# A change to a kernel

A Trainium2 kernel in Tile for eight cores. Each change is traced through the code before it is run; then its result is given, and at the end why.

## The inputs

From the reference program:

~~~python
D_MODEL = 1024
BATCH = 1
SEQ = 256
DEPTH = 2
DEC_BATCH = 1
DEC_SEQ = 256
PAST_LEN = 128
GRID_W = 64
N_HEADS = 8
N_KV_HEADS = 2
HEAD_DIM = 64
ATTN_W = N_HEADS * HEAD_DIM
KV_W = N_KV_HEADS * HEAD_DIM
ROPE_THETA = 10000.0
Q_BLOCK = 128
POOL_WINDOWS = (2, 4, 8, 16)
POOL_GROUP = 64
POOL_W = POOL_GROUP * len(POOL_WINDOWS)
CONV_W = 256
CONV_K = 31
N_BRANCH = 3
PROJ_W = ATTN_W + 2 * KV_W + POOL_W + 2 * CONV_W + N_BRANCH * D_MODEL
D_FF = 2816
N_EXPERTS = 8
TOP_K = 2
D_FF_EXPERT = 1408
N_DENSE = (DEPTH + 1) // 2
N_MOE = DEPTH // 2
ALPHA = (2 * DEPTH) ** 0.25
BETA = (8 * DEPTH) ** -0.25
LN_EPS = 1e-5
RMS_EPS = 1e-6
kernel_name = "hybrid_gated_encoder_two_batches"
~~~

The reference program's inputs, by name, type and shape, before any split over the cores:

~~~text
x_prompt: bfloat16 [1, 256, 1024]
x_sample: bfloat16 [1, 256, 1024]
w_in: bfloat16 [2, 1024, 4608]
b_gate: bfloat16 [2, 3072]
q_norm_g: bfloat16 [2, 64]
k_norm_g: bfloat16 [2, 64]
w_attn_out: bfloat16 [2, 512, 1024]
w_pool_mix: bfloat16 [2, 4, 64, 64]
pool_scale: bfloat16 [2, 256]
w_pool_out: bfloat16 [2, 256, 1024]
w_dw: bfloat16 [2, 31, 256]
b_dw: bfloat16 [2, 256]
conv_ln_g: bfloat16 [2, 256]
conv_ln_b: bfloat16 [2, 256]
w_conv_out: bfloat16 [2, 256, 1024]
w_out: bfloat16 [2, 1024, 1024]
ln1_g: bfloat16 [2, 1024]
ln1_b: bfloat16 [2, 1024]
w_ff_gate: bfloat16 [1, 1024, 2816]
w_ff_up: bfloat16 [1, 1024, 2816]
w_ff_down: bfloat16 [1, 2816, 1024]
w_router: bfloat16 [1, 1024, 8]
b_router: bfloat16 [1, 8]
w_e_gate: bfloat16 [1, 8, 1024, 1408]
w_e_up: bfloat16 [1, 8, 1024, 1408]
w_e_down: bfloat16 [1, 8, 1408, 1024]
ln2_g: bfloat16 [2, 1024]
ln2_b: bfloat16 [2, 1024]
~~~

## The kernel

This version passes the check below. Parts that the changes do not touch are left out, as marked.

~~~python
import math
import numpy as np
import ml_dtypes
import concourse.bass as bass
from concourse import mybir
BF = mybir.dt.bfloat16
F32 = mybir.dt.float32
I32 = mybir.dt.int32
AF = mybir.ActivationFunctionType
ALU = mybir.AluOpType
AX = mybir.AxisListType
ALL = ("core_a", "core_b", "hbm")
# ... lines 13 to 23 left out
        "w_e_up": (None, ALL, None, None),
        "w_e_down": (None, ALL, None, None),
        "b_gate": (None, ALL),
    }
def _dump(tc, name, ap):
    pass
def _consts():
    ident = np.eye(128)
    c = np.zeros((128, 7, 128))
    c[:, 0] = ident
# ... lines 34 to 40 stand in the diff
    fc[:, 1] = ((np.arange(128)[:, None] % 64) == (np.arange(128)[None, :] % 64)) / 1024.0
    rope = np.zeros((8, 128, 3, 2, 64))
    n_freq = 16
    inv = 10000.0 ** (-np.arange(n_freq) / n_freq)
    def tab(pos):
        row = (pos // 64)[:, None] * inv
        col = (pos % 64)[:, None] * inv
        cos = np.concatenate([np.cos(row), np.cos(row), np.cos(col), np.cos(col)], 1)
        sin = np.concatenate([-np.sin(row), np.sin(row), -np.sin(col), np.sin(col)], 1)
        return cos, sin
    band = np.zeros((8, 128, 4, 64))
    edge = np.zeros((8, 128, 2))
    for r in range(8):
        t0 = 64 * (r % 4)
        cq, sq = tab(t0 + np.arange(64))
        rope[r, :64, 0, 0], rope[r, :64, 0, 1] = cq, sq
        rope[r, 64:, 0, 0], rope[r, 64:, 0, 1] = cq, sq
        for h in range(2):
            ck, sk = tab(128 * h + np.arange(128))
# ... lines 60 to 72 left out
    return c.astype(bf16), rope.astype(bf16), band.astype(np.float32), edge.astype(np.float32), fc
def kernel(tc, ins, outs):
    nc = tc.nc
    V, S, P, T, SP = nc.vector, nc.scalar, nc.gpsimd, nc.tensor, nc.sync
# ... lines 77 to 80 left out
    with (
        tc.sbuf_pool(name="cpool", bufs=1) as cp,
        tc.sbuf_pool(name="wpool", bufs=1) as wp,
        tc.sbuf_pool(name="xpool", bufs=2) as xp,
# ... lines 85 to 87 left out
    ):
        def psum(dt=F32, n=None):
            n = n or (512 if dt == F32 else 1024)
            return pp.tile([128, n], dt, name="ps", tag="ps")
# ... lines 92 to 94 left out
        S.activation(out=tdum[:], in_=aug[:], func=AF.Tanh)
        x0 = xp.tile([128, 10, 8, 64], BF, name="xg", tag="xg")
# ... lines 97 to 99 left out
        NR = 73
# ... lines 101 to 104 left out
        S.dma_start(out=cst[:], in_=cst_d[:, :, :])
# ... lines 106 to 116 left out
        ident, o1024, o256, ones, tri = (cst[:, i, :] for i in range(5))
        iota = cst[:, 5:7, :].rearrange("p a b -> p (a b)")
# ... lines 119 to 121 left out
        S.dma_start(out=rope[:], in_=rope_d[ds(pid, 1)].rearrange("o p a b c -> p (o a) b c"))
        S.dma_start(out=edge[:], in_=edge_d[ds(pid, 1)].rearrange("o p a -> p (o a)"))
        qkg = cp.tile([128, 2, 2, 64], BF, name="qkg")
        P.dma_start(out=qkg[:, 0], in_=ins["q_norm_g"].rearrange("l c -> (l c)").partition_broadcast(128).rearrange("p (l c) -> p l c", l=2))
        P.dma_start(out=qkg[:, 1], in_=ins["k_norm_g"].rearrange("l c -> (l c)").partition_broadcast(128).rearrange("p (l c) -> p l c", l=2))
        for i, nm in enumerate(("ln1_g", "ln1_b", "ln2_g", "ln2_b")):
            P.dma_start(out=prmL[8 * i:8 * i + 8, :, :], in_=ins[nm].rearrange("l (c p) -> c l p", p=128))
        P.dma_start(out=band[:], in_=band_d[ds(pid, 1)].rearrange("o p a b -> p (o a) b"))
        wr = cp.tile([128, 8, 8], BF, name="wr")
        br = cp.tile([1, 8], BF, name="br")
# ... lines 132 to 138 left out
        def after(inst, gate):
            if gate is not None:
                tc.add_manual_dep(inst.ins, gate.ins.name, DEP, reason="pace")
            return inst
# ... lines 143 to 188 left out
        hprm = cp.tile([128, 2, NR], F32, name="hprm")
        lnT = cp.tile([128, 2, 32], F32, name="lnT")
        def build_prm():
            for l in range(2):
                pt = psum(BF)
                T.transpose(out=pt[:, 0:NR], in_=prm[:, l, :], identity=ident[0:NR, 0:NR])
                V.tensor_copy(out=prmT[:, l, :], in_=pt[:, 0:NR])
                V.tensor_scalar(out=hprm[:, l, :], in0=prmT[:, l, :], scalar1=0.5, scalar2=None, op0=ALU.mult)
        def build_lnprm():
            pt = psum(BF)
            for l in range(2):
                T.transpose(out=pt[:, 32 * l:32 * l + 32], in_=prmL[:, l, :], identity=ident[0:32, 0:32])
            V.tensor_copy(out=lnT[:], in_=pt[:, 0:64].rearrange("p (l c) -> p l c", l=2))
        cdiag = {}
        mark = {}
        def build_diag(l, gate=None, part=None):
# ... lines 205 to 207 left out
            for i in (range(62) if part is None else range(21 * part, min(62, 21 * part + 21))):
                sc = prmT[:, l, 11 + i:12 + i]
                if l == 0 and i % 8 in (2, 5):
                    after(P.tensor_scalar(out=cd[:, i, :], in0=ident, scalar1=sc, scalar2=None, op0=ALU.mult), gate)
                elif i % 3 == 0:
                    after(S.activation(out=cd[:, i, :], in_=ident, func=AF.Copy, scale=sc), gate)
                else:
                    after(V.tensor_scalar(out=cd[:, i, :], in0=ident, scalar1=sc, scalar2=None, op0=ALU.mult), gate)
# ... lines 216 to 231 left out
        def rsqrt(v, n, tag):
            y = ap_.tile([128, n], F32, name="ny", tag=tag + "y")
            a = ap_.tile([128, n], F32, name="na", tag=tag + "a")
            V.tensor_scalar(out=y[:].bitcast(I32), in0=v.bitcast(I32), scalar1=-0.5, scalar2=1594949135.0, op0=ALU.mult, op1=ALU.add)
            V.tensor_tensor(out=a[:], in0=y[:], in1=y[:], op=ALU.mult)
            V.tensor_tensor(out=a[:], in0=a[:], in1=v, op=ALU.mult)
            V.scalar_tensor_tensor(out=a[:], in0=a[:], scalar=-(10.0 / 3) * RC ** 2, in1=a[:], op0=ALU.add, op1=ALU.mult)
            V.scalar_tensor_tensor(out=y[:], in0=a[:], scalar=5.0 * RC ** 4, in1=y[:], op0=ALU.add, op1=ALU.mult)
            return y
        def new_xg():
            xg = xp.tile([128, 10, 8, 64], BF, name="xg", tag="xg")
            return xg
        def exchange(items):
            outs_ = [d for d, _, _ in items]
            waits = []
# ... lines 247 to 253 stand in the diff
            return waits
        def allgather_x(xg, y):
            mark["ag0"], mark["ag1"] = exchange([
                (xg[:, 1:9, 4 * hf:4 * hf + 4, :].rearrange("p r k t -> p r (k t)"),
                 y[:, 4 * hf:4 * hf + 4, :].rearrange("p k t -> p (k t)"), "ag") for hf in range(2)])
        def layernorm(pieces, scale, xres, l, i, xg_next):
            zz = ap_.tile([128, 2, 8, 64], BF, name="zz", tag="zz")
            z32 = ap_.tile([128, 8, 64], F32, name="z32", tag="z32")
            goff = 16 * i
            for n, (c0, c1, psrc) in enumerate(pieces):
                V.scalar_tensor_tensor(out=z32[:, c0:c1, :], in0=psrc.rearrange("p (c t) -> p c t", t=64), scalar=scale / ALPHA,
                                       in1=xres[:, c0:c1, :], op0=ALU.mult, op1=ALU.add)
                if n == 0:
                    S.activation(out=zz[:, 0, c0:c1, :], in_=z32[:, c0:c1, :], func=AF.Copy)
                else:
                    V.tensor_copy(out=zz[:, 0, c0:c1, :], in_=z32[:, c0:c1, :])
                S.activation(out=zz[:, 1, c0:c1, :], in_=z32[:, c0:c1, :], func=AF.Square)
            st = psum()
            for c in range(8):
                smm = T.matmul(out=st[:, 0:128], lhsT=o1024, rhs=zz[:, :, c, :], start=(c == 0), stop=(c == 7))
            warm(4, smm)
            m2 = ap_.tile([128, 64], F32, name="m2", tag="m2")
            S.activation(out=m2[:], in_=st[:, 0:64], func=AF.Square)
            V.tensor_tensor(out=z32[:], in0=z32[:], in1=st[:, 0:64].unsqueeze(1).to_broadcast([128, 8, 64]), op=ALU.subtract)
            zg = ap_.tile([128, 8, 64], F32, name="zg", tag="t1")
            for hf in range(2):
                h4 = slice(4 * hf, 4 * hf + 4)
                P.tensor_tensor(out=zg[:, h4], in0=z32[:, h4], in1=lnT[:, l, goff + 4 * hf:goff + 4 * hf + 4].unsqueeze(2).to_broadcast([128, 4, 64]), op=ALU.mult)
            var = ap_.tile([128, 64], F32, name="var", tag="var")
            V.scalar_tensor_tensor(out=var[:], in0=st[:, 64:128], scalar=1e-5 / ALPHA ** 2, in1=m2[:], op0=ALU.add, op1=ALU.subtract)
            rs = rsqrt(var[:], 64, "ln")
            y1 = ap_.tile([128, 8, 64], F32, name="y1", tag="z32")
            y = xp.tile([128, 8, 64], BF, name="xo", tag="xo")
            y32 = xp.tile([128, 8, 64], F32, name="xo32", tag="xo32")
            b4 = lnT[:, l, goff + 8:goff + 16].unsqueeze(2).to_broadcast([128, 8, 64])
            for hf in range(2):
                h4 = slice(4 * hf, 4 * hf + 4)
                V.tensor_tensor(out=y1[:, h4], in0=zg[:, h4], in1=rs[:].unsqueeze(1).to_broadcast([128, 4, 64]), op=ALU.mult)
                V.tensor_tensor(out=y[:, h4], in0=y1[:, h4], in1=b4[:, h4], op=ALU.add)
# ... lines 293 to 295 left out
            V.tensor_tensor(out=y32[:], in0=y1[:], in1=b4, op=ALU.add)
            return y, y32
        def mixer(l, w, xg, xown, xres):
# ... lines 299 to 302 left out
            def q_proj():
                psq = psum()
                for k in range(8):
                    for g in range(2):
                        T.matmul(out=psq[g * 64:(g + 1) * 64, 0:256], lhsT=xown[:, k, :], rhs=w["wq"][:, k, g * 256:(g + 1) * 256], start=(k == 0), stop=(k == 7))
# ... lines 308 to 314 left out
                t2 = ap_.tile([128, 4, 64], F32, name="r2" + nm, tag="r2" + nm)
# ... lines 316 to 351 left out
            def k_chain():
                vv = ap_.tile([128, 2, 128], BF, name="vv", tag="vv")
# ... lines 354 to 370 left out
            gr = ap_.tile([128, 8, 3, 64], BF, name="gr", tag="gr")
# ... lines 372 to 389 left out
            def xh_halo():
                V.tensor_scalar(out=xh[:, :, 0:15], in0=xg[:, ds(pid, 1), :, 49:64].rearrange("p o k t -> p (o k) t"), scalar1=edge[:, 0:1], scalar2=None, op0=ALU.mult)
                V.tensor_scalar(out=xh[:, :, 79:94], in0=xg[:, ds(pid + 2, 1), :, 0:15].rearrange("p o k t -> p (o k) t"), scalar1=edge[:, 1:2], scalar2=None, op0=ALU.mult)
            def conv_in():
                tcv = ap_.tile([128, 2, 94], F32, name="tcv", tag="tcv")
                hh = ap_.tile([128, 2, 94], BF, name="hh", tag="hh")
                for half in range(2):
                    pt = psum()
                    for gi in range(2):
                        for k in range(8):
                            T.matmul(out=pt[:, gi * 94:(gi + 1) * 94], lhsT=w["wconv"][:, k, gi * 256 + half * 128:gi * 256 + (half + 1) * 128], rhs=xh[:, k, :], start=(k == 0), stop=(k == 7))
                    S.activation(out=tcv[:, half, :], in_=pt[:, 94:188], func=AF.Tanh, scale=0.5)
                    V.scalar_tensor_tensor(out=hh[:, half, :], in0=tcv[:, half, :], scalar=1.0, in1=pt[:, 0:94], op0=ALU.add, op1=ALU.mult)
                return hh
            def pool_in():
                pu = psum()
                for k in range(8):
                    T.matmul(out=pu[0:79, 0:256], lhsT=xh[:, k, 7:86], rhs=w["wpool"][:, k, :], start=(k == 0), stop=(k == 7))
                us = ap_.tile([128, 256], F32, name="us", tag="us")
                S.activation(out=us[0:79, :], in_=pu[0:79, 0:256], func=AF.Copy)
                return us
            def pool_band(us):
                pb = psum()
                for g in range(4):
                    T.matmul(out=pb[(g % 2) * 64:(g % 2 + 1) * 64, (g // 2) * 64:(g // 2 + 1) * 64], lhsT=us[0:79, g * 64:(g + 1) * 64], rhs=band[0:79, g, :], start=True, stop=True)
                pd = ap_.tile([128, 2, 64], F32, name="pd", tag="pd")
                S.activation(out=pd[:], in_=pb[:, 0:128].rearrange("p (a c) -> p a c", a=2), func=AF.Copy)
                return pd
            def pool_mix(pd):
                pm = psum()
                for b in range(2):
                    T.matmul(out=pm[:, b * 64:(b + 1) * 64], lhsT=wmix[:, l, b, :], rhs=pd[:, b, :], start=True, stop=True)
                pf = ap_.tile([128, 2, 64], BF, name="pf", tag="pf")
                for b in range(2):
                    S.activation(out=pf[:, b, :], in_=pm[:, b * 64:(b + 1) * 64], func=AF.Copy, scale=prmT[:, l, 9 + b:10 + b])
                return pf
            pdws = [None]
            def conv_dw(hh, halves=(0, 1)):
                cd = cdiag[l]
                if 0 in halves:
                    pdws[0] = psum()
                pdw = pdws[0]
                for half in halves:
                    for k in range(31):
                        T.matmul(out=pdw[:, half * 64:(half + 1) * 64], lhsT=cd[:, half * 31 + k, :], rhs=hh[:, half, k:k + 64], start=(k == 0), stop=(k == 30))
                if 1 not in halves:
                    return None
                cz = ap_.tile([128, 2, 2, 64], BF, name="cz", tag="cz")
                cz32 = ap_.tile([128, 2, 64], F32, name="cz32", tag="cz32")
                for half in range(2):
                    S.activation(out=cz32[:, half, :], in_=pdw[:, half * 64:(half + 1) * 64], func=AF.Identity, bias=prmT[:, l, 7 + half:8 + half], scale=0.5)
                S.activation(out=cz[:, 1], in_=cz32[:], func=AF.Square)
                V.tensor_copy(out=cz[:, 0], in_=cz32[:])
                return cz, cz32
            def conv_ln(czs):
                cz, cz32 = czs
# ... lines 446 to 466 stand in the diff
                for j in (0, 2, 1, 3):
                    for g in range(2):
                        o = j % 2
                        T.matmul(out=pss[o][g * 64:(g + 1) * 64, (j // 2) * 256:(j // 2 + 1) * 256],
                                 lhsT=qT[o * 64:(o + 1) * 64, j // 2, g * 64:(g + 1) * 64], rhs=kT[o * 64:(o + 1) * 64, g, :], start=True, stop=True)
                nm = ap_.tile([128, 4], F32, name="nm", tag="nm")
                sm = ap_.tile([128, 4], F32, name="sm", tag="sm")
                rc = ap_.tile([128, 4], F32, name="rc", tag="rc")
                pr = ap_.tile([128, 4, 256], BF, name="pr", tag="pr")
                for o in range(2):
                    V.tensor_reduce(out=nm[:, 2 * o:2 * o + 2], in_=pss[o][:].rearrange("p (j c) -> p j c", c=256), axis=AX.X, op=ALU.max, negate=True)
                    for jj in range(2):
                        jx = 2 * o + jj
                        S.activation(out=pr[:, jx, :], in_=pss[o][:, jj * 256:(jj + 1) * 256], func=AF.Exp, bias=nm[:, jx:jx + 1], accum_out=sm[:, jx:jx + 1])
                for o in range(2):
                    V.reciprocal(out=rc[:, 2 * o:2 * o + 2], in_=sm[:, 2 * o:2 * o + 2])
                    for jx in (2 * o, 2 * o + 1):
                        V.tensor_scalar(out=pr[:, jx, :], in0=pr[:, jx, :], scalar1=rc[:, jx:jx + 1], scalar2=None, op0=ALU.mult)
                return pr
            def p_tr(pr):
                pT = ap_.tile([128, 4, 2, 128], BF, name="pT", tag="pT")
                for o in range(2):
                    pst = psum(BF)
                    for jj in range(2):
                        for h in range(2):
                            T.transpose(out=pst[:, (jj * 2 + h) * 128:(jj * 2 + h + 1) * 128], in_=pr[:, 2 * o + jj, h * 128:(h + 1) * 128], identity=ident)
                    src = pst[:, 0:512].rearrange("p (j h c) -> p j h c", j=2, h=2)
                    if o == 0:
                        S.activation(out=pT[:, 0:2], in_=src, func=AF.Copy)
                    else:
                        V.tensor_copy(out=pT[:, 2:4], in_=src)
                return pT
            def pv(vv, pT):
                po = psum()
                for g in range(2):
                    for h in range(2):
                        T.matmul(out=po[g * 64:(g + 1) * 64, 0:256], lhsT=vv[:, h, g * 64:(g + 1) * 64], rhs=pT[:, :, h, g * 64:(g + 1) * 64], start=(h == 0), stop=(h == 1))
                aT = ap_.tile([128, 4, 64], BF, name="aT", tag="aT")
                V.tensor_copy(out=aT[:], in_=po[:, 0:256].rearrange("p (j c) -> p j c", c=64))
                return aT
            brm = [None]
            def branch(wt, src, nk, perm):
                pbr = psum()
                for c in range(8):
                    for k in range(nk):
                        brm[0] = T.matmul(out=pbr[:, c * 64:(c + 1) * 64], lhsT=w[wt][:, k, c * 128:(c + 1) * 128], rhs=src[:, perm(k), :], start=(k == 0), stop=(k == nk - 1))
                return pbr
            macc = ap_.tile([128, 8, 64], F32, name="macc", tag="th0")
            mtmp = ap_.tile([128, 8, 64], F32, name="mtmp", tag="th1")
            def gated(out, b, pbr, hf=None):
                h4 = slice(0, 8) if hf is None else slice(4 * hf, 4 * hf + 4)
                V.scalar_tensor_tensor(out=out[:, h4], in0=gv[:, 8 * b:8 * b + 8, :][:, h4], scalar=1.0,
                                       in1=pbr[:].rearrange("p (c t) -> p c t", t=64)[:, h4], op0=ALU.add, op1=ALU.mult)
            idn = lambda k: k
            xh_own()
            if l == 0:
                for hf in range(2):
                    xs_copy(hf)
# ... lines 525 to 527 left out
                kd, vv = k_chain()
# ... lines 529 to 539 left out
                hh = conv_in()
                pr = scores(qT, kT)
                us = pool_in()
                build_lnprm()
                for wl in range(2):
                    for a in range(2):
                        after(V.tensor_copy(out=wmix[a * 64:(a + 1) * 64, wl, :, a * 64:(a + 1) * 64], in_=wmixb[a * 64:(a + 1) * 64, wl]), mark["gs0"])
                czs = conv_dw(hh)
                pd = pool_band(us)
                pT = p_tr(pr)
                aT = pv(vv, pT)
                cf = conv_ln(czs)
                pf = pool_mix(pd)
            else:
                psq = q_proj()
                qr = q_chain(psq)
                gates(0, 0, 4)
                kv_proj(0, 4)
                kv_proj(4, 8)
                load_mixer2(1, w, mark["ag1"])
                kd, vv = k_chain()
                xh_halo()
                hh = conv_in()
                gates(1, 0, 4)
                gates(2, 0, 4)
# ... lines 565 to 582 stand in the diff
            warm(4, brm[0])
# ... lines 584 to 594 stand in the diff
                for hf in range(2):
                    for c in range(4):
                        for k in range(4 * kh, 4 * kh + 4):
                            wmm = T.matmul(out=pws[hf][:, c * 64:(c + 1) * 64], lhsT=w["wo"][:, k, (4 * hf + c) * 128:(4 * hf + c + 1) * 128], rhs=mg[:, k, :], start=(k == 0 and c == 0), stop=(k == 7 and c == 3))
            warm(3, wmm)
            pieces = [(4 * hf, 4 * hf + 4, pws[hf][:, 0:256]) for hf in range(2)]
            y, y32 = layernorm(pieces, 0.5, xres, l, 0, xn)
            return y, y32, xn
        def mixer_m(*a):
            with tc.manual_schedule(engines={mybir.EngineType.PE}):
                return mixer(*a)
        def load_tail():
            for nm, tg in (("w_e_gate", None), ("w_e_up", "fmem")):
                wexp[nm] = wp.tile([128, 8, 1408], BF, name=nm, tag=tg or nm)
            load_exp(((0, 256), (256, 512)), mark["a2a"])
        def load_exp(fs, gate):
            for f0, f1 in fs:
                for nm in ("w_e_gate", "w_e_up"):
                    after(SP.dma_start(out=wexp[nm][:, :, f0:f1], in_=ins[nm][0, 0, :, f0:f1].rearrange("(k p) c -> p k c", p=128)), gate)
        w1 = {}
        wexp = {}
        def ffn(xg, wg, wu, wd, sizes, cB, xres, l):
            nf = len(sizes)
            xn = None
            if cB is None:
                xn = new_xg()
                P.memset(xn[:, 0:10:9, :, :], 0.0)
            hT = ap_.tile([128, nf, 512], BF, name="hT", tag="gr" if nf == 3 else "cd")
            acc = {}
            def gu(fi, k0, k1):
                fs = sizes[fi]
                for j, wt in ((0, wg), (1, wu)):
                    if k0 == 0:
                        acc[fi, j] = psum()
                    for k in range(k0, k1):
                        mark["ffn%d_%d_%d" % (l, fi, k)] = T.matmul(out=acc[fi, j][0:fs, :], lhsT=wt[:, k, fi * 128:fi * 128 + fs], rhs=xg[:, 1:9, k, :], start=(k == 0), stop=(k == 7))
# ... lines 631 to 636 left out
            for fi, fs in enumerate(sizes):
# ... lines 638 to 645 left out
                S.activation(out=th[0:fs], in_=pg[0:fs], func=AF.Tanh, scale=0.5)
                V.scalar_tensor_tensor(out=th[0:fs], in0=th[0:fs], scalar=1.0, in1=pg[0:fs], op0=ALU.add, op1=ALU.mult)
# ... lines 648 to 650 left out
            ysb = xp.tile([128, 2, 8, 4, 64], BF, name="ysb", tag="xg")
            for pc in range(2):
                ys = ysb[:, pc]
                yr = ap_.tile([128, 8, 256], BF, name="yr%d" % pc, tag="R4" if pc == 0 else "G4")
                for mm in range(4):
# ... lines 656 to 659 left out
                    src = py[:].rearrange("p (r t) -> p r t", t=64)
                    if cB is not None:
                        V.tensor_tensor(out=ys[:, :, mm, :], in0=src, in1=cB[:].rearrange("p (r t) -> p r t", t=64), op=ALU.mult)
                    elif mm % 2 == 0:
                        V.tensor_copy(out=ys[:, :, mm, :], in_=src)
                    else:
                        S.activation(out=ys[:, :, mm, :], in_=src, func=AF.Copy)
                pieces.append(yr)
            exchange([(pieces[pc][:], ysb[:, pc].rearrange("p r c t -> p r (c t)"), "a2a") for pc in range(2)])
            res = []
            for pc in range(2):
                pr_ = psum()
                for r in range(8):
                    rmm = T.matmul(out=pr_[:, 0:256], lhsT=ident, rhs=pieces[pc][:, r, :], start=(r == 0), stop=(r == 7))
                if pc == 0:
                    warm(5, rmm)
                res.append((pc * 4, pc * 4 + 4, pr_[:, 0:256]))
# ... lines 677 to 679 left out
        for t in range(4):
            pt = psum(BF)
            for k in range(8):
                T.transpose(out=pt[:, k * 128:(k + 1) * 128], in_=xr[:, t, k * 128:(k + 1) * 128], identity=ident)
            src = pt[:].rearrange("p (k r t) -> p r k t", k=8, r=2)
            dst = x0[:, 1 + 2 * t:3 + 2 * t, :, :]
            for r in range(2):
                if r == 0:
                    V.tensor_copy(out=dst[:, r], in_=src[:, r])
                else:
                    S.activation(out=dst[:, r], in_=src[:, r], func=AF.Copy)
        xown = xp.tile([128, 8, 64], BF, name="xo", tag="xo")
        V.tensor_copy(out=xown[:], in_=x0[:, ds(pid + 1, 1), :, :].rearrange("p o k t -> p (o k) t"))
# ... lines 693 to 696 left out
        def load_ffn():
# ... lines 698 to 701 left out
            SP.dma_start(out=wr[:], in_=ins["w_router"][0].rearrange("(k p) e -> p k e", p=128))
            SP.dma_start(out=br[:], in_=ins["b_router"][:, :])
        xa, xa32, x1 = mixer_m(0, w, x0, xown, xown)
        _dump(tc, "xa", xa)
        w1.update(load_mixer(1, mark["ag1"]))
        xb, xb32, x2 = ffn(x1, wfg, wfu, wfd, [128, 128, 96], None, xa32, 0)
        _dump(tc, "xb", xb)
        xc, xc32, x3 = mixer_m(1, w1, x2, xb, xb32)
        wed = wp.tile([128, 12, 1024], BF, name="wed", tag="early")
        _dump(tc, "xc", xc)
        wsc = wp.tile([128, 8192], BF, name="wsc", tag="wo")
        wsd = wp.tile([128, 4096], BF, name="wsd", tag="wao")
# ... lines 714 to 720 stand in the diff
        SelT = wsd[:, 0:1024].rearrange("p (a t) -> p a t", a=2)
        SelT2 = wsd[:, 1024:2048].rearrange("p (a t) -> p a t", a=2)
        hm = ap_.tile([128, 6912], BF, name="hm", tag="cd")
        hT = hm[:, 0:2816].rearrange("p (f s) -> p f s", f=11)
# ... lines 725 to 761 stand in the diff
            after(SP.dma_start(out=wed[:, 2 * q:2 * q + n], in_=ins["w_e_down"][0, 0, 256 * q:256 * q + 128 * n].rearrange("(k p) c -> p k c", p=128)), agx)
# ... lines 763 to 810 stand in the diff
            wg, wu = wexp["w_e_gate"], wexp["w_e_up"]
            for fi in range(11):
                pgu = psum()
                for j, wt in ((0, wg), (1, wu)):
                    for d in range(8):
                        gum[0] = T.matmul(out=pgu[:, j * 256:(j + 1) * 256], lhsT=wt[:, d, fi * 128:(fi + 1) * 128], rhs=xgT[:, d, :], start=(d == 0), stop=(d == 7))
                th = ap_.tile([128, 256], F32, name="th", tag="th%d" % (fi % 2))
                S.activation(out=th[:], in_=pgu[:, 0:256], func=AF.Tanh, scale=0.5)
                V.scalar_tensor_tensor(out=th[:], in0=th[:], scalar=1.0, in1=pgu[:, 0:256], op0=ALU.add, op1=ALU.mult)
# ... lines 820 to 822 left out
        def down(ydst, csl):
            for a in range(2):
                for dh in range(2):
                    py = psum()
                    for fi in range(11):
                        T.matmul(out=py[:], lhsT=hT[:, fi, a * 128:(a + 1) * 128], rhs=wed[:, fi, dh * 512:(dh + 1) * 512], start=(fi == 0), stop=(fi == 10))
                    dst = ydst[:, a, dh * 512:(dh + 1) * 512]
                    V.tensor_scalar(out=dst[:, 0:256], in0=py[:, 0:256], scalar1=csl[:, a:a + 1], scalar2=None, op0=ALU.mult)
                    S.activation(out=dst[:, 256:512], in_=py[:, 256:512], func=AF.Copy, scale=csl[:, a:a + 1])
        def scatter(q, st, yv, evac):
            for r2 in range(4):
                psc = psum()
                for rr in range(2):
                    r = 2 * r2 + rr
                    for a in range(2):
                        for h in range(2):
                            T.matmul(out=psc[h * 64:(h + 1) * 64, rr * 256:(rr + 1) * 256], lhsT=st[:, a, r * 64:(r + 1) * 64],
                                     rhs=yv[:, a, h * 512 + q * 256:h * 512 + q * 256 + 256], start=(a == 0), stop=(a == 1))
# ... lines 841 to 850 stand in the diff
        gate_up(mid)
# ... lines 852 to 860 stand in the diff
            gate_up()
            down(ysb2, csl2)
            for q in range(2):
                scatter(q, SelT2, ysb2, lambda r2, src: V.tensor_copy(out=ysx[:, 2 * r2:2 * r2 + 2, 256 * q:256 * q + 256], in_=src))
        ys = xp.tile([128, 8, 512], BF, name="ys", tag="xg")
        yrs, ysqs = [], []
# ... lines 867 to 873 stand in the diff
        z = ap_.tile([128, 512], F32, name="z", tag="t1")
        zsq = ap_.tile([128, 512], F32, name="zsq", tag="z32")
        zg = ap_.tile([128, 512], F32, name="zgF", tag="th1")
        ss = ap_.tile([128, 2, 2], F32, name="ss")
        for q in range(2):
            pr_ = psum()
            for r in range(8):
                rmm = T.matmul(out=pr_[:, 0:256], lhsT=ident, rhs=yrs[q][:, r, :], start=(r == 0), stop=(r == 7))
            if q == 0:
                warm(4, rmm)
            qs = slice(256 * q, 256 * q + 256)
            V.scalar_tensor_tensor(out=z[:, qs], in0=pr_[:, 0:256], scalar=0.5 / ALPHA, in1=xrt[:, qs], op0=ALU.mult, op1=ALU.add, accum_out=ss[:, 0, q:q + 1])
            S.activation(out=zsq[:, qs], in_=z[:, qs], func=AF.Square, accum_out=ss[:, 1, q:q + 1])
            V.tensor_tensor(out=zg[:, qs], in0=z[:, qs], in1=lnF[:, 0, qs], op=ALU.mult)
        pst = psum()
        T.matmul(out=pst[:, 0:4], lhsT=fc[:, 1, :], rhs=ss[:].rearrange("p a b -> p (a b)"), start=True, stop=True)
        mv = ap_.tile([128, 2], F32, name="mv")
        V.tensor_reduce(out=mv[:], in_=pst[:, 0:4].rearrange("p (a b) -> p a b", a=2), axis=AX.X, op=ALU.add)
        var = ap_.tile([128, 1], F32, name="fvar")
        V.tensor_tensor(out=var[:], in0=mv[:, 0:1], in1=mv[:, 0:1], op=ALU.mult)
        V.scalar_tensor_tensor(out=var[:], in0=mv[:, 1:2], scalar=1e-5 / ALPHA ** 2, in1=var[:], op0=ALU.add, op1=ALU.subtract)
        rs = rsqrt(var[:], 1, "fin")
        nmr = ap_.tile([128, 1], F32, name="nmr")
        V.scalar_tensor_tensor(out=nmr[:], in0=mv[:, 0:1], scalar=-1.0, in1=rs[:], op0=ALU.mult, op1=ALU.mult)
        t2 = ap_.tile([128, 512], F32, name="t2", tag="th0")
        fo = ap_.tile([128, 512], BF, name="fo", tag="mg")
        fg = wsd[:, 0:4096].rearrange("p (r d) -> p r d", r=8)
        for q in range(2):
            qs = slice(256 * q, 256 * q + 256)
            V.scalar_tensor_tensor(out=t2[:, qs], in0=lnF[:, 0, qs], scalar=nmr[:, 0:1], in1=lnF[:, 1, qs], op0=ALU.mult, op1=ALU.add)
            V.scalar_tensor_tensor(out=fo[:, qs], in0=zg[:, qs], scalar=rs[:, 0:1], in1=t2[:, qs], op0=ALU.mult, op1=ALU.add)
        exchange([(fg[:, :, 256 * q:256 * q + 256], fo[:, 256 * q:256 * q + 256], "ag") for q in range(2)])
        for q in range(2):
            qs = slice(256 * q, 256 * q + 256)
            for i in range(2):
                for h in range(2):
                    (SP if h == 0 else S).dma_start(
                        out=outs[i][0].rearrange("(r t) (h d) -> h t r d", t=64, h=2)[h][:, :, qs], in_=fg[h * 64:(h + 1) * 64, 4 * i:4 * i + 4, qs])
~~~

## The check

Each version is built for the chip and then run in the instruction-level simulator with its race detector on. The run must end, and the outputs must be finite and agree with the reference within bounds. A version can fail by a data race, a semaphore race, a deadlock, NaN or inf, wrong values, a read of memory that it has not written, or a refusal by the build. The simulator fills memory that was never written with NaN and refuses most reads of bytes that still belong to an earlier tile. Tile gives a tile its slot at its first write; tiles of one tag take their slots in the order in which the code first writes them, while other ready work may be reordered; a deadlock over slots is found when the kernel is built. The race detector takes semaphore waits and drains, with what follows from them, as order. Queue order serves between TensorE's matmuls and transposes, except in the row-tile case below; on another engine it does not order a compute instruction's write after an earlier compute instruction's read, whatever the distance. It also counts as data races, when nothing orders them, two engines on one PSUM bank and 32-partition quadrant, reads included; two matmuls from different row tiles of one tiling mode into one bank and quadrant; and two Pool instructions in which different Q7 cores both read or both write the same 16 partitions, the cores being counted from each operand's start partition. A wait on an engine's compute instruction covers its earlier compute instructions. Most reads of SBUF or PSUM bytes last written under another tensor's name are refused, padding included.

## Change 1, to the kernel above

~~~diff
--- before.py
+++ after.py
@@ -34,7 +34,7 @@
     c[:, 1] = 1.0 / 1024
     c[:, 2] = 1.0 / 256
     c[:, 3] = 1.0
-    c[:, 4] = (np.arange(128)[:, None] % 64) < (np.arange(128)[None, :] % 64)
+    c[:, 4] = np.arange(128)[:, None] < np.arange(128)[None, :]
     c[:, 5:7] = (np.arange(256) - 256.0).reshape(2, 128)
     fc = np.zeros((128, 2, 128), np.float32)
     fc[:, 0] = ident
@@ -247,7 +247,8 @@
             with tc.collective(replica_groups=G8, shared_outs=outs_, sems=len(items)) as cc:
                 incs = []
                 for (d, src, kind), sem in zip(items, cc.sems):
-                    pat = {"repeat": "R p f -> S p R f"} if kind == "ag" else {"rearrange": "R p S f -> S p R f"}
+                    pat = {"ag": {"repeat": "R p f -> S p R f"}, "a2a": {"rearrange": "R p S f -> S p R f"},
+                           "tok": {"repeat": "R (j q) f -> S (R q) j f", "sizes": {"j": 4, "q": 16}}}[kind]
                     incs.append(cc.remote_dma_broadcast_einops(d, src, remote_sem=sem, **pat))
                 for d, sem, inc in zip(outs_, cc.sems, incs):
                     waits.append(cc.wait_inc(sem, inc, acquire=[d]))
@@ -446,21 +447,22 @@
                 pcs = psum()
                 for half in range(2):
                     T.matmul(out=pcs[:, 0:128], lhsT=o256, rhs=cz[:, :, half, :], start=(half == 0), stop=(half == 1))
-                cmean = ap_.tile([128, 64], F32, name="cmean", tag="cmean")
-                V.tensor_copy(out=cmean[:], in_=pcs[:, 0:64])
+                cm2 = ap_.tile([128, 64], F32, name="cm2", tag="cmean")
+                S.activation(out=cm2[:], in_=pcs[:, 0:64], func=AF.Square)
+                cy = ap_.tile([128, 2, 64], F32, name="cy", tag="cy")
+                V.tensor_tensor(out=cy[:], in0=cz32[:], in1=pcs[:, 0:64].unsqueeze(1).to_broadcast([128, 2, 64]), op=ALU.subtract)
                 cvar = ap_.tile([128, 64], F32, name="cvar", tag="cvar")
-                V.tensor_tensor(out=cvar[:], in0=cmean[:], in1=cmean[:], op=ALU.mult)
-                V.scalar_tensor_tensor(out=cvar[:], in0=pcs[:, 64:128], scalar=1e-5, in1=cvar[:], op0=ALU.add, op1=ALU.subtract)
+                V.scalar_tensor_tensor(out=cvar[:], in0=pcs[:, 64:128], scalar=1e-5, in1=cm2[:], op0=ALU.add, op1=ALU.subtract)
                 crs = rsqrt(cvar[:], 64, "cv")
-                cy = ap_.tile([128, 2, 64], F32, name="cy", tag="cy")
-                V.tensor_tensor(out=cy[:], in0=cz32[:], in1=cmean[:].unsqueeze(1).to_broadcast([128, 2, 64]), op=ALU.subtract)
                 V.tensor_tensor(out=cy[:], in0=cy[:], in1=crs[:].unsqueeze(1).to_broadcast([128, 2, 64]), op=ALU.mult)
                 cth = ap_.tile([128, 2, 64], F32, name="cth", tag="cth")
+                cyh = ap_.tile([128, 2, 64], F32, name="cyh", tag="cyh")
                 cf = ap_.tile([128, 2, 64], BF, name="cf", tag="cf")
                 for half in range(2):
-                    V.tensor_scalar(out=cy[:, half, :], in0=cy[:, half, :], scalar1=hprm[:, l, 3 + half:4 + half], scalar2=hprm[:, l, 5 + half:6 + half], op0=ALU.mult, op1=ALU.add)
-                S.activation(out=cth[:], in_=cy[:], func=AF.Tanh)
-                V.scalar_tensor_tensor(out=cf[:], in0=cth[:], scalar=1.0, in1=cy[:], op0=ALU.add, op1=ALU.mult)
+                    g_, b_ = hprm[:, l, 3 + half:4 + half], hprm[:, l, 5 + half:6 + half]
+                    S.activation(out=cth[:, half, :], in_=cy[:, half, :], func=AF.Tanh, scale=g_, bias=b_)
+                    V.tensor_scalar(out=cyh[:, half, :], in0=cy[:, half, :], scalar1=g_, scalar2=b_, op0=ALU.mult, op1=ALU.add)
+                V.scalar_tensor_tensor(out=cf[:], in0=cth[:], scalar=1.0, in1=cyh[:], op0=ALU.add, op1=ALU.mult)
                 return cf
             def scores(qT, kT):
                 pss = [psum(), psum()]
@@ -565,18 +567,17 @@
                 qT = q_tr(qr)
                 kT = k_tr(kd)
                 us = pool_in()
-                conv_dw(hh, (0,))
                 pr = scores(qT, kT)
-                czs = conv_dw(hh, (1,))
+                czs = conv_dw(hh)
                 gates(0, 4, 8)
                 gates(1, 4, 8)
-                pd = pool_band(us)
                 cf = conv_ln(czs)
                 gates(2, 4, 8)
                 load_tail()
+                pT = p_tr(pr)
+                pd = pool_band(us)
+                aT = pv(vv, pT)
                 pf = pool_mix(pd)
-                pT = p_tr(pr)
-                aT = pv(vv, pT)
             pp_ = branch("wpo", pf, 2, idn)
             pa = branch("wao", aT, 4, lambda k: 2 * (k % 2) + k // 2)
             pc = branch("wco", cf, 2, idn)
@@ -584,11 +585,16 @@
             mg = ap_.tile([128, 8, 64], BF, name="mg", tag="mg")
             gated(mtmp, 1, pp_)
             gated(macc, 0, pa)
-            V.tensor_tensor(out=macc[:], in0=macc[:], in1=mtmp[:], op=ALU.add)
+            mtp = ap_.tile([128, 8, 64], F32, name="mtp", tag="z32")
             for hf in range(2):
                 h4 = slice(4 * hf, 4 * hf + 4)
-                gated(mtmp, 2, pc, hf)
-                V.tensor_tensor(out=mg[:, h4], in0=macc[:, h4], in1=mtmp[:, h4], op=ALU.add)
+                P.tensor_tensor(out=macc[:, h4], in0=macc[:, h4], in1=mtmp[:, h4], op=ALU.add)
+            for hf in range(2):
+                h4 = slice(4 * hf, 4 * hf + 4)
+                gated(mtp, 2, pc, hf)
+            for hf in range(2):
+                h4 = slice(4 * hf, 4 * hf + 4)
+                V.tensor_tensor(out=mg[:, h4], in0=macc[:, h4], in1=mtp[:, h4], op=ALU.add)
             xn = new_xg() if l == 0 else None
             pws = [psum(), psum()]
             for kh in range(2):
@@ -714,7 +720,7 @@
         fc = wp.tile([128, 2, 128], F32, name="fc", tag="wpo")
         lnF = wp.tile([128, 2, 512], BF, name="lnF", tag="wco")
         SP.dma_start(out=fc[:], in_=fc_d[:, :, :])
-        Sel = wsc[:, 0:2048].rearrange("p (r s) -> p r s", r=8)
+        Sel = wsc[:, 0:1024].rearrange("p (r s) -> p r s", r=4)
         xgT = wsc[:, 2048:4096].rearrange("p (d s) -> p d s", d=8)
         ysb = wsc[:, 4096:6144].rearrange("p (a d) -> p a d", a=2)
         ysb2 = wsc[:, 6144:8192].rearrange("p (a d) -> p a d", a=2)
@@ -725,37 +731,35 @@
         ysx = hm[:, 2816:6912].rearrange("p (r d) -> p r d", r=8)
         pl = psum()
         for k in range(8):
-            for h in range(2):
-                T.matmul(out=pl[h * 64:(h + 1) * 64, 0:8], lhsT=xc[:, k, :], rhs=wr[:, k, :], start=(k == 0), stop=False)
-        for h in range(2):
-            T.matmul(out=pl[h * 64:(h + 1) * 64, 0:8], lhsT=ones[0:1, 0:64], rhs=br[:], start=False, stop=True)
+            T.matmul(out=pl[0:64, 0:8], lhsT=xc[:, k, :], rhs=wr[:, k, :], start=(k == 0), stop=False)
+        T.matmul(out=pl[0:64, 0:8], lhsT=ones[0:1, 0:64], rhs=br[:], start=False, stop=True)
         pt = psum(BF)
         for c in range(8):
-            h = c // 4
-            lastt = T.transpose(out=pt[h * 64:(h + 1) * 64, (c % 4) * 128:(c % 4 + 1) * 128], in_=xc[:, c, :], identity=ident)
+            lastt = T.transpose(out=pt[0:64, c * 128:(c + 1) * 128], in_=xc[:, c, :], identity=ident)
         xrt = ap_.tile([128, 512], F32, name="xrt", tag="zz")
         pr32 = psum()
         for c in range(8):
             h = c // 4
             T.transpose(out=pr32[h * 64:(h + 1) * 64, (c % 4) * 128:(c % 4 + 1) * 128], in_=xc32[:, c, :], identity=fc[:, 0, :])
         warm(7, lastt)
-        xts = ap_.tile([128, 512], BF, name="xts", tag="mg")
-        S.activation(out=xts[:], in_=pt[:, 0:512], func=AF.Copy)
-        mx = ap_.tile([128, 8], F32, name="mx")
-        V.max(out=mx[:], in_=pl[:, 0:8])
-        nmx = ap_.tile([128, 1], F32, name="nmx")
+        xts = ap_.tile([64, 1024], BF, name="xts", tag="gr")
+        S.activation(out=xts[:, 0:512], in_=pt[0:64, 0:512], func=AF.Copy)
+        mx = ap_.tile([64, 8], F32, name="mx")
+        V.max(out=mx[:], in_=pl[0:64, 0:8])
+        nmx = ap_.tile([64, 1], F32, name="nmx")
         V.tensor_scalar(out=nmx[:], in0=mx[:, 0:1], scalar1=-1.0, scalar2=None, op0=ALU.mult)
-        ex = ap_.tile([128, 8], F32, name="ex")
-        S.activation(out=ex[:], in_=pl[:, 0:8], func=AF.Exp, bias=nmx[:, 0:1])
-        cm = ap_.tile([128, 8], F32, name="cm")
-        sme = ap_.tile([128, 1], F32, name="sme")
-        V.scalar_tensor_tensor(out=cm[:], in0=pl[:, 0:8], scalar=mx[:, 1:2], in1=ex[:], op0=ALU.is_ge, op1=ALU.mult, accum_out=sme[:])
-        rce = ap_.tile([128, 1], F32, name="rce")
+        ex = ap_.tile([64, 8], F32, name="ex")
+        S.activation(out=ex[:], in_=pl[0:64, 0:8], func=AF.Exp, bias=nmx[:, 0:1])
+        V.tensor_copy(out=xts[:, 512:1024], in_=pt[0:64, 512:1024])
+        cm = ap_.tile([64, 8], F32, name="cm")
+        sme = ap_.tile([64, 1], F32, name="sme")
+        V.scalar_tensor_tensor(out=cm[:], in0=pl[0:64, 0:8], scalar=mx[:, 1:2], in1=ex[:], op0=ALU.is_ge, op1=ALU.mult, accum_out=sme[:])
+        rce = ap_.tile([64, 1], F32, name="rce")
         V.reciprocal(out=rce[:], in_=sme[:])
         V.tensor_scalar(out=cm[:], in0=cm[:], scalar1=rce[:, 0:1], scalar2=None, op0=ALU.mult)
-        cmg = ap_.tile([128, 8, 8], F32, name="cmg")
-        xtm = xp.tile([128, 8, 512], BF, name="xtm", tag="xg")
-        _, _, agx = exchange([(xtm[:, :, 0:256], xts[:, 0:256], "ag"), (cmg[:], cm[:], "ag"), (xtm[:, :, 256:512], xts[:, 256:512], "ag")])
+        cmg = ap_.tile([128, 4, 8], F32, name="cmg")
+        xtm = xp.tile([128, 4, 1024], BF, name="xtm", tag="xg")
+        _, _, agx = exchange([(xtm[:, :, 0:512], xts[:, 0:512], "tok"), (cmg[:], cm[:], "tok"), (xtm[:, :, 512:1024], xts[:, 512:1024], "tok")])
         load_exp(((512, 768), (768, 1024), (1024, 1280), (1280, 1408)), agx)
         for q in range(6):
             n = min(2, 11 - 2 * q)
@@ -763,48 +767,43 @@
         for i, nm in enumerate(("ln2_g", "ln2_b")):
             for h in range(2):
                 SP.dma_start(out=lnF[h * 64:(h + 1) * 64, i, :], in_=ins[nm][1, h * 512:(h + 1) * 512].partition_broadcast(64))
-        S.activation(out=xrt[:], in_=pr32[:], func=AF.Copy)
-        ce = ap_.tile([128, 8], F32, name="ce")
+        ce = ap_.tile([128, 4], F32, name="ce")
         V.tensor_copy(out=ce[:], in_=cmg[:, :, ds(pid, 1)].rearrange("p r o -> p (r o)"))
-        mask = ap_.tile([128, 9], BF, name="mask")
-        P.memset(mask[:, 8:9], 0.0)
-        V.tensor_scalar(out=mask[:, 0:8], in0=ce[:], scalar1=0.0, scalar2=None, op0=ALU.is_gt)
+        mask = ap_.tile([128, 5], BF, name="mask")
+        P.memset(mask[:, 4:5], 0.0)
+        V.tensor_scalar(out=mask[:, 0:4], in0=ce[:], scalar1=0.0, scalar2=None, op0=ALU.is_gt)
         pps = psum()
-        T.matmul(out=pps[:, 0:9], lhsT=tri[0:64, :], rhs=mask[0:64, :], start=True, stop=False)
-        for r in range(8):
-            T.matmul(out=pps[:, r + 1:9], lhsT=ones[0:64, :], rhs=mask[0:64, r:r + 1].to_broadcast([64, 8 - r]), start=False, stop=(r == 7))
-        posv = ap_.tile([128, 8], F32, name="posv")
-        V.scalar_tensor_tensor(out=posv[:], in0=mask[:, 0:8], scalar=-256.0, in1=pps[:, 0:8], op0=ALU.mult, op1=ALU.add)
+        T.matmul(out=pps[:, 0:5], lhsT=tri, rhs=mask[:], start=True, stop=False)
+        for j in range(4):
+            T.matmul(out=pps[:, j + 1:5], lhsT=ones, rhs=mask[:, j:j + 1].to_broadcast([128, 4 - j]), start=False, stop=(j == 3))
+        posv = ap_.tile([128, 4], F32, name="posv")
+        V.scalar_tensor_tensor(out=posv[:], in0=mask[:, 0:4], scalar=-256.0, in1=pps[:, 0:4], op0=ALU.mult, op1=ALU.add)
         cnt = ap_.tile([1, 1], I32, name="cnt")
-        ceh = ap_.tile([128, 8, 2], BF, name="ceh")
+        ceh = ap_.tile([128, 4, 2], BF, name="ceh")
         def build_sel(pv_):
-            for r in range(8):
-                V.tensor_scalar(out=Sel[:, r, :], in0=iota, scalar1=pv_[:, r:r + 1], scalar2=None, op0=ALU.is_equal)
+            for j in range(4):
+                V.tensor_scalar(out=Sel[:, j, :], in0=iota, scalar1=pv_[:, j:j + 1], scalar2=None, op0=ALU.is_equal)
         def gather():
-            pb = [[psum(), psum()], [psum(), psum()]]
-            for c in range(4):
-                for r in range(8):
-                    for h in range(2):
-                        T.matmul(out=pb[h][c // 2][:, (c % 2) * 256:(c % 2 + 1) * 256], lhsT=xtm[h * 64:(h + 1) * 64, r, c * 128:(c + 1) * 128],
-                                 rhs=Sel[h * 64:(h + 1) * 64, r, :], start=(r == 0), stop=(r == 7))
+            for c in range(8):
+                if c % 2 == 0:
+                    pb = psum()
+                for j in range(4):
+                    T.matmul(out=pb[:, (c % 2) * 256:(c % 2 + 1) * 256], lhsT=xtm[:, j, c * 128:(c + 1) * 128], rhs=Sel[:, j, :], start=(j == 0), stop=(j == 3))
                 if c % 2 == 1:
-                    for h in range(2):
-                        src = pb[h][c // 2][:].rearrange("p (a s) -> p a s", a=2)
-                        dst = xgT[:, 4 * h + c - 1:4 * h + c + 1, :]
-                        if h == 0:
-                            V.tensor_copy(out=dst, in_=src)
-                        else:
-                            S.activation(out=dst, in_=src, func=AF.Copy)
+                    src = pb[:].rearrange("p (a s) -> p a s", a=2)
+                    V.tensor_copy(out=xgT[:, c - 1, :], in_=src[:, 0])
+                    S.activation(out=xgT[:, c, :], in_=src[:, 1], func=AF.Copy)
         def sel_t(dst, csl):
             ptr = psum(BF)
             for a in range(2):
-                for r in range(8):
-                    T.transpose(out=ptr[:, a * 512 + r * 64:a * 512 + r * 64 + 64], in_=Sel[0:64, r, a * 128:(a + 1) * 128], identity=ident[0:64, 0:64])
-            S.activation(out=dst, in_=ptr[:, 0:1024].rearrange("p (a t) -> p a t", a=2), func=AF.Copy)
+                for j in range(4):
+                    T.transpose(out=ptr[:, a * 512 + j * 128:a * 512 + j * 128 + 128], in_=Sel[:, j, a * 128:(a + 1) * 128], identity=ident)
+            for a in range(2):
+                S.activation(out=dst[:, a, :].rearrange("p (r j q) -> p j r q", r=8, j=4), in_=ptr[:, a * 512:a * 512 + 512].rearrange("p (j r q) -> p j r q", j=4, r=8), func=AF.Copy)
             pcs = psum()
             for a in range(2):
-                for r in range(8):
-                    T.matmul(out=pcs[:, 2 * a:2 * a + 2], lhsT=Sel[0:64, r, a * 128:(a + 1) * 128], rhs=ceh[0:64, r, :], start=(r == 0), stop=(r == 7))
+                for j in range(4):
+                    T.matmul(out=pcs[:, 2 * a:2 * a + 2], lhsT=Sel[:, j, a * 128:(a + 1) * 128], rhs=ceh[:, j, :], start=(j == 0), stop=(j == 3))
             V.tensor_reduce(out=csl[:], in_=pcs[:, 0:4].rearrange("p (a b) -> p a b", a=2), axis=AX.X, op=ALU.add)
         gum = [None]
         def gate_up(mid=None):
@@ -841,10 +840,11 @@
                 evac(r2, psc[:].rearrange("p (r d) -> p r d", r=2))
         csl = ap_.tile([128, 2], F32, name="csl")
         def mid():
-            after(V.memset(ysx, 0.0), gum[0])
+            after(P.memset(ysx, 0.0), gum[0])
+            S.activation(out=xrt[:], in_=pr32[:], func=AF.Copy)
             V.tensor_copy(out=ceh[:, :, 0], in_=ce[:])
             V.tensor_tensor(out=ceh[:, :, 1], in0=ce[:], in1=ceh[:, :, 0], op=ALU.subtract)
-            V.tensor_copy(out=cnt[:], in_=pps[0:1, 8:9])
+            V.tensor_copy(out=cnt[:], in_=pps[0:1, 4:5])
             sel_t(SelT, csl)
         build_sel(posv)
         gather()
@@ -852,9 +852,9 @@
         nsl = nc.values_load(cnt[0:1, 0:1], engines=(mybir.EngineType.PE, mybir.EngineType.Activation, mybir.EngineType.DVE), min_val=0, max_val=512)
         down(ysb, csl)
         with tc.If(nsl > 256):
-            posv2 = ap_.tile([128, 8], F32, name="posv2")
+            posv2 = ap_.tile([128, 4], F32, name="posv2")
             csl2 = ap_.tile([128, 2], F32, name="csl2")
-            V.scalar_tensor_tensor(out=posv2[:], in0=mask[:, 0:8], scalar=-256.0, in1=posv[:], op0=ALU.mult, op1=ALU.add)
+            V.scalar_tensor_tensor(out=posv2[:], in0=mask[:, 0:4], scalar=-256.0, in1=posv[:], op0=ALU.mult, op1=ALU.add)
             build_sel(posv2)
             gather()
             sel_t(SelT2, csl2)
@@ -867,7 +867,14 @@
         for q in range(2):
             yr = ap_.tile([128, 8, 256], BF, name="yr%d" % q, tag="R4" if q == 0 else "G4")
             ysq = ys[:].rearrange("p r d -> p (r d)")[:, 2048 * q:2048 * q + 2048].rearrange("p (r d) -> p r d", r=8)
-            scatter(q, SelT, ysb, lambda r2, src: V.tensor_tensor(out=ysq[:, 2 * r2:2 * r2 + 2, :], in0=src, in1=ysx[:, 2 * r2:2 * r2 + 2, 256 * q:256 * q + 256], op=ALU.add))
+            def evac_add(r2, src):
+                o_, x_ = ysq[:, 2 * r2:2 * r2 + 2, :], ysx[:, 2 * r2:2 * r2 + 2, 256 * q:256 * q + 256]
+                if r2 % 2 == 0:
+                    V.tensor_tensor(out=o_, in0=src, in1=x_, op=ALU.add)
+                else:
+                    S.activation(out=o_, in_=src, func=AF.Copy)
+                    V.tensor_tensor(out=o_, in0=o_, in1=x_, op=ALU.add)
+            scatter(q, SelT, ysb, evac_add)
             yrs.append(yr)
             ysqs.append(ysq)
         exchange([(yrs[q][:], ysqs[q], "a2a") for q in range(2)])
~~~

### Trace

1. The hunks in order:
 - The `tri` constant becomes a strict triangle over all 128 rows.
 - `exchange` gains a "tok" pattern with sizes j=4, q=16.
 - `conv_ln` reads PSUM `pcs` directly. `cm2` takes tag "cmean" and `cyh` is a new tag.
 - The layer-1 order of conv, pool and attention parts changes.
 - The merge adds on P and uses `mtp` (tag "z32").
 - `Sel` shrinks to 1024 columns.
 - Router tiles go to 64 partitions, and `xts` becomes [64,1024] on tag "gr".
 - `xtm` is [128,4,1024] and `cmg` [128,4,8].
 - Position, gather and `sel_t` loops run over j=0..3.
 - `mid` memsets on P and evacuates `pr32`.
 - The scatter evacuation is split between S and V.

2. Does the exchange fill all of `xtm` and `cmg`? The pattern is `"R (j q) f -> S (R q) j f"`. The source has 64 = 4·16 partitions. The destination has 8·16 = 128 partitions and 4 rows j. Rank R's token 16j+q lands at partition 16R+q, row j. Token 0 of rank 0 goes to (0,0), token 37 of rank 3 (j=2, q=5) to (53,2), and token 63 of rank 7 to (127,3). The three items cover `xtm` columns 0:512 and 512:1024, plus `cmg`. Every byte is written, and `cc.wait_inc(sem, inc, acquire=[d])` runs per item.

3. Is that transfer legal? Its source splits the partition axis, and the Trainium skill warns that a DMA's SBUF access pattern whose later dim steps whole partitions mis-addresses. It advises separate DMAs. How `remote_dma_broadcast_einops` cuts the pattern into DMAs is not printed. The kernel hands it an einops pattern with explicit sizes, not a raw access pattern, so no printed line shows the forbidden form. This stays a residual risk.

4. Sources of the exchange. `pt[0:64, c * 128:(c + 1) * 128]` for c=0..7 fills 1024 bf16 values, exactly one 2 KiB bank. Each transpose takes [128,64] to [64,128]. S copies 0:512 and V copies 512:1024 out of the same bank; both are tracked reads of one tile, so Tile serializes them. `xts` needs 2048 bytes, and "gr" already holds 8·3·64·2 = 3072. The `pl` rows 0:64 are all written before `V.max`, `Exp` and the masked product, which read only 0:64. Rows 64:128 of `pl` and `pt` are no longer read.

5. Positions. `tri[k,m]` is k<m, so `pps[m,j]` starts as the count of earlier partitions in column j. Then `ones` adds column 0's total to columns 1:5, column 1's to 2:5, column 2's to 3:5, and column 3's to 4:5. The first matmul writes columns 0:5 with `start=True`, so the later ones accumulate onto set bits. Column 4 begins at zero because of `P.memset(mask[:, 4:5], 0.0)` and ends as the full count. `pps[0:1, 4:5]` is then the right source for `cnt`. Only `mask` rows covered by `cmg` are used, and those are all 128.

6. Selection. `posv` is pos−256 for a chosen token, and `iota` covers −256..−1. An unchosen token has pos ≥ 0 and matches nothing. For the second half, `posv2` is pos−512: pos 256 gives −256 (slot 0), while pos 255 gives −257, which has no match. `Sel` is 4·256 = 1024 columns, as sliced, and `build_sel` writes every j before `gather` reads.

7. Gather. For c=0, j=0..3 accumulate into columns 0:256 of `pb`. For c=1 the same goes into 256:512, where `start` clears the bank's bits only after the first group has ended. Then V writes `xgT[:, 0, :]` and S writes `xgT[:, 1, :]`. At c=7 they write chunks 6 and 7. K is the full 128, so there are no differing row tiles. All eight chunks are written before `gate_up`.

8. Does `sel_t` restore token order? The transpose for j puts token (r,q) at column 128j+16r+q. The output view `"p (r j q) -> p j r q"` with r=8, j=4 stores it at 64r+16j+q, which is the rank's own order. For r=3, j=2, q=5 that is 229 = 192+37, and `scatter` slices `r * 64:(r + 1) * 64`. Both views have shape [128,4,8,16]. The weights use the same `Sel[:, j]` and `ceh[:, j, :]` pairs, in two consecutive groups of one bank.

9. Does the late evacuation of `pr32` starve PSUM? It now stays live through `gather` and up to `mid`, as `pps` does. The copy in `mid` depends only on the `pr32` transposes and the "zz" slot, whose former user finished in the layernorm. It does not wait on any later matmul, and this part is outside `mixer_m`'s fixed PE order, so a slot wait on PE leaves the copy able to run. The line where `mid` is called is left out. `xrt` has its writer in `mid`, before the read that forms `z`.

10. `P.memset(ysx, 0.0)` writes SBUF and carries the same gate. Writers inside the `If` and readers in `evac_add` name the same tile, so Tile orders them. `evac_add` is called at once, within its own q, so its captured `ysq` and `q` are current. On odd r2, S writes `o_` and V adds in place. The extra bf16 rounding is a relative error of about 2^-9, and where no overflow occurred the added term is zero.

11. `conv_ln`: `cm2` is the mean squared, and `cvar` is E[x²]+eps−mean², as before. `cy` takes one PSUM and one SBUF input, which VectorE allows. Tanh of `g_`·cy+`b_` equals the former tanh of the affine result, and `cyh` holds that same affine value. The ScalarE page permits [128,1] pointer scale and bias. The new tag costs 512 bytes per partition; the pool total cannot be formed.

12. Merge. P adds two SBUF tiles in two halves, both starting at partition 0, so each Q7 core keeps its own partitions. `mtp` takes 2048 bytes, the "z32" size. Its last read forms `mg`, which the output matmuls need before the layernorm writes its `z32`, so even a single slot frees in time. The earlier layernorm's `y1` is consumed by V alone.

13. Layer-1 order. `conv_dw(hh)` runs both halves, so `pdw` is allocated and `cz, cz32` are returned. `pd`, `pT`, `aT` and `pf` each come before their reader, and `us` is written before `pool_band`. Each PSUM tile is drained by S or V work whose inputs come from earlier PE work, so the fixed PE order closes no cycle in the printed lines.

14. No certain fault was found. The riskiest new access is the partition-splitting remote write of `xtm`. Its coverage closes by `"R (j q) f -> S (R q) j f"` with j=4, q=16, and its order by `acquire=[d]`. Remaining doubts are the helper's lowering of that pattern and the PSUM occupancy around the hidden `mid` call. The forecast is a pass.

Verdict before the run: it passes the check (chance of passing: 82 in 100).

### Result

The version passed the check.

## Why change 1 passed

A near version read memory that it had not written, or went out of bounds:

~~~text
concourse.bass_interp.WorkerFailure: Worker process crashed during simulation: 1 (exit code 1), 2 (exit code 1), 3 (exit code 1), 4 (exit code 1), 5 (exit code 1), 6 (exit code 1), 7 (exit code 1), 8 (exit code 1)
Worker 1 raised RuntimeError: Attempt to read data for psum tensor ps_1834 (id: 81) accessed memory that's potentially conflicting with
- ps_1588 (line 91, id: 74)
(The other workers' errors are in this exception's `raised`, and on stderr.)
~~~

From that version to this one:

~~~diff
--- before.py
+++ after.py
@@ -845,5 +845,5 @@
             V.tensor_copy(out=ceh[:, :, 0], in_=ce[:])
             V.tensor_tensor(out=ceh[:, :, 1], in0=ce[:], in1=ceh[:, :, 0], op=ALU.subtract)
-            V.tensor_copy(out=cnt[:], in_=pps[0:1, 8:9])
+            V.tensor_copy(out=cnt[:], in_=pps[0:1, 4:5])
             sel_t(SelT, csl)
         build_sel(posv)
~~~

The likeliest break was the token count. The tokens now lie in 4 rows j, where each rank fills 16 partitions of every row, instead of 8 rows r of one rank each, so the prefix matmul in `pps` shrank from 9 columns to 5: `T.matmul(out=pps[:, 0:5], lhsT=tri, rhs=mask[:], start=True, stop=False)`, then `pps[:, j + 1:5]` for j = 0..3. The total therefore moved from column 8 to column 4.

`V.tensor_copy(out=cnt[:], in_=pps[0:1, 4:5])` follows that move. Column 4 starts at 0 because of `P.memset(mask[:, 4:5], 0.0)` and then gains the totals of columns 0, 1, 2 and 3, so it holds the full count that `values_load` reads and `tc.If(nsl > 256)` tests.

The near version differs in that one read only. `pps[0:1, 8:9]` is a column that no matmul of this tile writes, so its bytes were last written under an earlier tile of the shared tag "ps". The message fits: a read of `ps_1834` conflicting with `ps_1588`. Only this line differs, and the PSUM tile that it reads is `pps`, so `ps_1834` is `pps`.

The deciding rule is the checker's: most reads of SBUF or PSUM bytes last written under another tensor's name are refused, and this copy's read is one of them. On a chip the near version would take a stale word as the count and could choose the wrong arm of `tc.If(nsl > 256)`; not run.

The trace in hindsight. Step 5 decided it: it added up columns 0 to 4, found the full total in column 4 and so closed the exact read on which the near version failed. Step 14 nevertheless named the `xtm` write as the riskiest access, not the count.

The result settles the doubt of step 3, as far as the simulator goes: the "tok" pattern delivered usable data. It also settles step 9's doubt about slots, since the build found no deadlock. Step 3 rested on a helper whose lowering is not printed. Step 9 rested on a left-out call of `mid`, and step 12's claim that `y1` is consumed by V alone leaves the unprinted lines of `layernorm` unseen.

To carry over. When a change shrinks a tile's written columns, find every later read with a hard-coded column of that tile, here the count taken from the last column, and check that it moved with the writes.
